# A change to a kernel

A Trainium2 kernel in raw Bass. Each change is traced through the code before it is run; then its result is given, and at the end why.

## The inputs

From the reference program:

~~~python
D_MODEL = 1024
BATCH = 1
SEQ = 256
DEPTH = 1
HEAD_DIM = 64
NSA_HEADS = 8
NSA_GROUPS = 2
NSA_REP = NSA_HEADS // NSA_GROUPS
CMP_BLOCK = 32
CMP_STRIDE = 16
CMP_HIDDEN = 256
SEL_BLOCK = 64
SEL_TOPK = 16
NSA_WINDOW = 512
NSA_QBLOCK = 128
SWA_HEADS = 8
SWA_KV_HEADS = 2
SWA_REP = SWA_HEADS // SWA_KV_HEADS
SWA_WINDOW = 128
SWA_QBLOCK = 128
D_FF = 4 * D_MODEL
NUM_BUCKETS = 32
MAX_DISTANCE = 1024
N_BIAS_HEADS = NSA_HEADS + SWA_HEADS
RMS_EPS = 1e-6
NSA_Q_DIM = NSA_HEADS * HEAD_DIM
NSA_KV_DIM = NSA_GROUPS * HEAD_DIM
SWA_Q_DIM = SWA_HEADS * HEAD_DIM
SWA_KV_DIM = SWA_KV_HEADS * HEAD_DIM
IN_SIZES = (NSA_Q_DIM,) + (NSA_KV_DIM,) * 6 + (3 * NSA_HEADS, SWA_Q_DIM, SWA_KV_DIM, SWA_KV_DIM, D_MODEL, D_MODEL)
IN_DIM = int(sum(IN_SIZES))
IN_OFFSETS = tuple(int(o) for o in np.cumsum(IN_SIZES)[:-1])
EPS = 1e-6
POOL_WINDOWS = (2, 4, 8, 16)
POOL_GROUPS = 4
POOL_WIDTH = D_MODEL // 2
POOL_GROUP_DIM = POOL_WIDTH // POOL_GROUPS
DN_HEADS = 8
CONV_WIDTH = 4
def setup_inputs(seed=0):
    out = dict(first_inputs(seed))
    for name, value in second_inputs(seed + 1).items():
        if name != "x":
            out[name + "_2"] = value
    return out
def setup_inputs(seed=0):
    import zlib
    import numpy as np
    out = dict(_drawn_inputs(seed))
    spreads = {}
    factors = {'attn_sinks': 6.288, 'dn_norm_w_2': 4.043, 'ffn_norm_w_2': 2.957}
    for name, (base, spread) in spreads.items():
        noise = np.random.default_rng([zlib.crc32(name.encode()), seed]).standard_normal(out[name].shape)
        drawn = base * np.exp(spread * noise) if base else spread * noise
        out[name] = jnp.asarray(drawn.astype(out[name].dtype))
    for name, factor in factors.items():
        out[name] = (out[name] * factor).astype(out[name].dtype)
    return out
~~~

## The kernel

This version passes the check below. Parts that the changes do not touch are left out, as marked.

~~~python
import concourse.bass as bass
from concourse import mybir
from contextlib import ExitStack
T = 256
D = 1024
UNITS = 457
class Sem:
    def __init__(self, handle):
        self.handle = handle
        self.value = 0
    def add(self, n):
        self.value += n
# ... lines 13 to 29 left out
    def do(self, fn, after=(), signal=True):
# ... lines 31 to 69 left out
def program(nc, I, out, tap=None):
# ... lines 71 to 79 left out
    with ctx:
# ... lines 81 to 85 left out
        big = sb("big", [128, 32768], F32)
# ... lines 87 to 278 left out
        def scaled_by(stat, name):
            def spread():
                tok[name] = stat.into(RSB)
            return {"hooks": {1: stat.sums, 4: spread}, "at": 4}
# ... lines 283 to 300 left out
        class Stat:
# ... lines 302 to 338 left out
            def spread(self):
                b = banks[self.bank]
                for tile in range(2):
                    t = pe.mm(b[:, T + 128 * tile:T + 128 * tile + 128],
                              RS2[:, 2 + tile:3 + tile].broadcast_to([128, 128]), ident[:, :], True, True, self.t,
                              tok["ident"], signal=True)
                return b[:, T:2 * T], t
            def into(self, dst, *after):
                rs, t = self.spread()
                a = act.act(dst, rs, AF.Copy, t, *after)
                idle[self.bank] = [a]
                return a
        tok = {}
        A = Arena(0, 32768)
        H = A.take(2048, T)
        RSA, RSB, RTMP, ACC = A.take(T), A.take(T), A.take(T), A.take(T)
        SQ4 = big[:, A.at - T:A.at + 3 * T].rearrange("p (a b) -> p a b", b=T)
        SQ = A.take(SQN * T, T)
        TMP = A.take(1024, T)
        BASE = A.at
        def unscaled(c, gain, ok, *free):
            g = gain[:, c:c + 1]
            h = act.act(XH[:, c, :], H[:, c, :], AF.Copy, ok, c_ready, *free, scale=g)
            l = dve.stt(XL[:, c, :], H[:, c, :], g, XH[:, c, :].bitcast(F32), ALU.mult, ALU.subtract, h, *free)
            return [h, l]
        def scaled_side(gain, rs_name, name, free, last=None, pace=1):
            got = tok[name] = {}
            m = {}
            free = list(free)
            while rs_name not in tok:
                yield
            for c in range(9):
                while c == 8 and last and not tok.get(last):
                    yield
                if c < 8:
                    m[c] = dve.stt(TMP[:, c % 2, :], H[:, c, :], gain[:, c:c + 1], RSB, ALU.mult, ALU.mult,
                                   tok[rs_name], got.get(c - 2))
                if c:
                    got[c - 1] = split_into(GH[:, c - 1, :], GL[:, c - 1, :], TMP[:, (c - 1) % 2, :], m[c - 1], *free,
                                            tok.get(last))
                for _ in range(pace):
                    yield
            tok[name + "_all"] = True
        s_x = [sem(f"x{i}") for i in range(4)]
        x_ok = []
        for i in range(4):
            x_ok += [sp.dma(H[:, 2 * i:2 * i + 2, :], I["xT"][:, 2 * i:2 * i + 2, :], s_x[i])] * 2
            if i < 2:
                st.fetch(i + 1)
        tok["ident"] = sp.dma(ident[:, :], I["ident"], s_ident)
        QN_QS = A.take(2048, T)
        QN, QS = QN_QS[:, 0:4, :], QN_QS[:, 4:8, :]
        KS, KW, KK = A.take(T), A.take(T), A.take(T)
        V = A.take(2 * 384, 384)
        GT = A.take(48, 24)
        SA, SB = A.take(2048, T), A.take(2048, T)
        BT = A.take(4096, T)
        KC2, VC2 = A.take(2 * 258, 258), A.take(2 * 258, 258)
        CX, CV = A.take(480, 30), A.take(480, 30)
        W1K, W1V = A.take(4096, 256), A.take(4096, 256)
        MIS = A.take(1560)
        s_l1 = sem("l1")
        POS = MIS[:, 0:32]
        W2K = MIS[:, 32:288].rearrange("p (a b) -> p a b", b=128)
        W2V = MIS[:, 288:416].rearrange("p (a b) -> p a b", b=64)
        RELB = MIS[0:32, 416:432]
        ONEH = MIS[0:32, 432:816]
        BMASK = MIS[0:16, 816:1200]
        SINK = MIS[:, 1200:1208]
        CM = MIS[:, 1208:1268].rearrange("p (a b) -> p a b", b=30)
        SEL = MIS[0:30, 1268:1396]
        HID = MIS[:, 1396:1516].rearrange("p (a b) -> p a b", b=30)
        KCT = MIS[:, 1516:1548]
        s_bias = sem("bias")
        for a, b in ((RELB, I["relb"]), (ONEH, I["oneh"]), (BMASK, I["bmask"])):
            bias_ok = sp.dma(a, b, s_bias)
        s_w1k, s_w1v = ([sem(f"{x}{j}") for j in range(4)] for x in ("w1k", "w1v"))
        Z = W1K.rearrange("p a b -> p (a b)")
        BDV = Z[:, 0:512].rearrange("p (a b) -> p a b", b=64)
        OA = Z[:, 512:1536].rearrange("p (t a b) -> p t a b", t=2, b=64)
        OB = Z[:, 1536:2560].rearrange("p (t a b) -> p t a b", t=2, b=64)
        TMPO = Z[:, 2560:3072].rearrange("p (a b) -> p a b", b=64)
        VCS = Z[0:30, 3072:3136]
        HTM = Z[0:30, 512:1024]
        PCT = [Z[:, 3136 + 128 * i:3264 + 128 * i] for i in range(2)]
        Z = W1V.rearrange("p a b -> p (a b)")
        NS_ = 4
        S = [A.take(512, T) for i in range(NS_)]
        NP_ = 4
        PTS = [Z[:, 512 * i:512 * i + 512] for i in range(NP_)]
        Z = A.take(512)
        ST = Z[:, 0:128].rearrange("p (t a b) -> p t a b", t=2, b=8)
        NM = Z[:, 128:192].rearrange("p (a b) -> p a b", b=8)
        SUM = Z[:, 192:256].rearrange("p (a b) -> p a b", b=8)
        GS = Z[:, 256:304].rearrange("p (a b) -> p a b", b=24)
        NS = Z[:, 304:312]
        HRS = Z[:, 328:330]
        W8 = Z[:, 312:328].rearrange("p (a b) -> p a b", b=8)
        Z = A.take(256)
        SC = Z.rearrange("p (t a b) -> p t a b", t=2, b=16)
        pad_ok = [dve.memset(SC[:, :, :, 15:16], 0.0), dve.memset(KCT, 0.0)]
        stat = Stat(7, 8, ring=[SQ[:, i, :] for i in range(3)] + [TMP[:, i, :] for i in range(4)])
        X = {}
        for c in range(8):
            X[c] = unscaled(c, COL["mix_pre"], x_ok[c])
            if c == 1:
                st.split(1)
            if c == 3:
                st.split(2)
                st.fetch(4)
                for a, b in ((POS, I["pos"]), (W2K, I["w2k"]), (W2V, I["w2v"]), (SINK, I["sinks"]), (CM, I["cmask"]),
                             (SEL, I["sel"])):
                    l1_ok = sp.dma(a, b, s_l1)
        st.split(3)
        for c in range(8):
            stat.add(H[:, c, :], x_ok[c])
        def bias_side():
            VB = flat(QS)[0:16, 0:384]
            b, free = take_bank(6)
            t = pe.mm(b[0:16, 0:384], RELB, ONEH, True, True, free, bias_ok, signal=True)
            t = dve.tt(VB, b[0:16, 0:384], BMASK, ALU.add, t, bias_ok)
            idle[6] = [t]
            s_w, s_r = sem("toep_w"), sem("toep_r")
            scr = nc.dram_tensor("toeplitz", [16, 16, 384], F32).ap()
            t = sp.dma(scr, VB[:, None, :].broadcast_to([16, 16, 384]), s_w, t)
            tok["vb"] = t
            for a in range(8):
                yield
                src = bass.AP(scr.tensor, 127 - 16 * a, [[383, 16], [6144, 16], [1, 256]])
                r = sp.dma(BT[16 * a:16 * a + 16, :, :], src, s_r, t)
            tok["bt"] = r
            for which, w, src, s in (("w1k", W1K, I["w1k"], s_w1k), ("w1v", W1V, I["w1v"], s_w1v)):
                for j in range(4):
                    yield
                    tok[which, j] = sp.dma(w[:, 4 * j:4 * j + 4, :], src[:, 4 * j:4 * j + 4, :], s[j])
                    yield
        def ev_kc(dst, name):
            def f(ps, t):
                a = dve.tt(dst[0:64, 0, 1:257], ps[0:64, :], RSB[0:64, :], ALU.mult, t, tok["rs1"])
                b = dve.tt(dst[64:128, 1, 0:256], ps[64:128, :], RSB[64:128, :], ALU.mult, t)
                s = sem("sw_" + name)
                sp.dma(dst[64:128, 0, 0:256], dst[0:64, 0, 1:257], s, a)
                d = sp.dma(dst[0:64, 1, 1:257], dst[64:128, 1, 0:256], s, b)
                tok[name] = [b, d]
                return b
            return f
        def ev_scale(dst, name, *after):
            def f(ps, t):
                tok[name] = dve.tt(dst, ps, RSB, ALU.mult, t, [tok[a] for a in after])
                return tok[name]
            return f
        def ev_act(dst, name, func, *after, **kw):
            def f(ps, t):
                tok[name] = act.act(dst, ps, func, t, *after, **kw)
                return tok[name]
            return f
        def compress_side():
            while "vc" not in tok:
                yield
            yield
            for src, dst, col, name in ((KC2, CX, 0, "kc"), (VC2, CV, 16, "vc")):
                v = src[:, :, 1:257].rearrange("p g (n j two) -> p g j n two", j=8, two=2)
                o = dst.rearrange("p j (g n) -> p g j n", n=15)
                for half in range(2):
                    p = POS[:, col + 8 * half:col + 8 * half + 8]
                    for g in range(2):
                        ready = dve.tt(o[:, g, 8 * half:8 * half + 8, :], v[:, g, :, half:half + 15, 0],
                                       p[:, :, None].broadcast_to([128, 8, 15]), ALU.add, tok[name], l1_ok)
                tok["x" + name] = ready
            yield
# ... lines 509 to 617 left out
        def a_bias(s):
            tile, kind, c, g, heads, q, k, v, n, run = geometry(s)
            b = banks[3 + s % 2]
            for i, h in enumerate(heads):
                init = NS[:, h:h + 1] if kind == 2 else 3e38
                t = dve.do(lambda e, o=S[s % NS_][:, i, 0:n], i0=b[:, T * i:T * i + n],
                           i1=BT[:, (8 if kind == 2 else 0) + h, T - n:T], init=init, nm=NM[:, run, h:h + 1]:
                           e.tensor_tensor_reduce(o, i0, i1, -0.125, init, ALU.add, ALU.min, nm),
                           [exps[s], tok["bt"], freed.get(s - NS_), tok["ns"] if kind == 2 else None])
            idle[3 + s % 2] = [t]
            exps[s] = t
        def a_exp(s):
            tile, kind, c, g, heads, q, k, v, n, run = geometry(s)
            for i, h in enumerate(heads):
                x = S[s % NS_][:, i, 0:n]
                t = act.act(x, x, AF.Exp, exps[s], scale=-1.0, bias=NM[:, run, h:h + 1], accum_out=SUM[:, run, h:h + 1])
            exps[s] = t
        def a_transpose(s):
            tile, kind, c, g, heads, q, k, v, n, run = geometry(s)
            i = (5, 2)[s % 2]
            b, free = take_bank(i)
            for m in range(2 * (tile + 1)):
                t = pe.tr(b[:, 128 * m:128 * m + 128], S[s % NS_][:, m // (tile + 1), 128 * (m % (tile + 1)):
                                                                 128 * (m % (tile + 1)) + 128],
                          ident[:, :], free, exps[s], tok["ident"], signal=m == 2 * tile + 1)
            freed[s] = t
            pts[s] = t
        def a_evac(s):
            tile = steps[s][0]
            i = (5, 2)[s % 2]
            w = 256 * (tile + 1)
            t = act.act(PTS[s % NP_][:, 0:w], banks[i][:, 0:w], AF.Copy, pts[s], pv.get(s - NP_), tok["w1"])
            idle[i] = [t]
            pts[s] = t
        def a_values(s):
            tile, kind, c, g, heads, q, k, v, n, run = geometry(s)
            nb = tile + 1
            i = 6 + run % 2
            free = None
            if c == 0:
                _, free = take_bank(i)
            for m, h in enumerate(heads):
                for j in range(nb):
                    t = pe.mm(banks[i][:, 64 * h:64 * h + 64], PTS[s % NP_][:, (m * nb + j) * 128:(m * nb + j) * 128 + 128],
                              V[:, j, v:v + 64], j == 0, j == nb - 1, free, pts[s], tok["v"],
                              signal=m == 1 and j == nb - 1)
            pv[s] = t
        def a_finish(s):
            tile, kind, c, g, heads, q, k, v, n, run = geometry(s)
            if c < 3:
                return
            i = 6 + run % 2
            r = ST[:, tile, 4 + kind, :]
            if kind == 2:
                e = dve.tt(W8[:, tile, :], NM[:, run, :], NS, ALU.subtract, exps[s])
                e = act.act(W8[:, tile, :], W8[:, tile, :], AF.Exp, e)
                e = dve.tt(SUM[:, run, :], SUM[:, run, :], W8[:, tile, :], ALU.add, e)
                e = dve.recip(r, SUM[:, run, :], e)
            else:
                e = dve.recip(r, SUM[:, run, :], exps[s])
                e = dve.tt(r, r, GS[:, tile, 8 + 8 * kind:16 + 8 * kind], ALU.mult, e, tok["gs"])
            o = banks[i][:, :].rearrange("p (a b) -> p a b", b=64)
            sc = r[:, :, None].broadcast_to([128, 8, 64])
            if kind == 2:
                o_ok[1] = dve.tt(OB[:, tile, :, :], o, sc, ALU.mult, pv[s], e)
                idle[i] = [o_ok[1]]
            else:
                t = dve.tt(TMPO, o, sc, ALU.mult, pv[s], e, o_ok[0])
                idle[i] = [t]
                o_ok[0] = dve.tt(OA[:, tile, :, :], OA[:, tile, :, :], TMPO, ALU.add, t)
                if kind == 0:
                    return
            later(1, lambda: to_features((OA, OB)[kind // 2], 4 * (kind // 2), tile, o_ok[kind // 2], i))
        up_in = {}
        def to_features(src, chunk0, tile, ok, i):
            b, free = take_bank(i)
            for c in range(4):
                t = pe.tr(b[:, 128 * c:128 * c + 128], src[:, tile, 2 * c:2 * c + 2, :].rearrange("p a b -> p (a b)"),
                          ident[:, :], free, ok, signal=c == 3)
            ps = b[:, :].rearrange("p (a b) -> p a b", b=128)
            ts = slice(128 * tile, 128 * tile + 128)
            r = split_into(GH[:, chunk0:chunk0 + 4, ts], GL[:, chunk0:chunk0 + 4, ts], ps, t)
            idle[i] = list(r)
            for c in range(4):
                up_in.setdefault(chunk0 + c, []).extend(r)
        turn_list = []
        s = 0
        while s < len(steps):
            m = 2 if steps[s][0] == 0 else 1
# ... lines 707 to 713 stand in the diff
            n = len(turn_list)
            for turn in range(n + len(stages) - 1):
                while (turn >= 3 and "v" not in tok) or (turn >= 5 and "oc" not in tok) or (turn >= 12 and "qs3" not in tok):
                    yield
                for ks in spread:
                    for k in ks:
                        if 0 <= turn - k < n:
                            for s in turn_list[turn - k]:
                                stages[k][0](s)
                    yield
            tok["attn"] = True
        mains[:] = [[0, 1, 2, 3], 0]
        turns[0] = 4
        sides.append(bias_side())
        tiles([ev_kc(KC2, "kc"), ev_kc(VC2, "vc"), ev_scale(KS, "ks", "rs1"), ev_scale(KW, "kw", "rs1")]
              + [ev_scale(QN[:, c, :], f"qn{c}", "rs1") for c in range(2)], xs, X, stat=stat, name="rs1")
        sides.append(compress_side())
        sides.append(compressed_side())
        for c in range(2, 4):
            tile(ev_scale(QN[:, c, :], f"qn{c}", "rs1"), xs, X)
        sides.append(attention_side())
        st.share = 448
        mains[:] = [[0, 1], 1]
        i0, i1 = 2, 0
        (b0, f0), (b1, f1) = take_bank(i0), take_bank(i1)
        half_rs = dve.ts(HRS, RS2[:, 2:4], 0.5, None, ALU.mult, None, stat.t)
        for u in range(4):
            def parts(u=u):
                v, wh, wl, h_ok, l_ok = st.take()
                for kk in range(2):
                    k = 2 * u + kk
                    w = slice(512 * kk, 512 * kk + 512)
                    for b, f, ts in ((b0, f0, slice(0, 128)), (b1, f1, slice(128, 256))):
                        pe.mm(b[:, :], XH[:, k, ts], wh[:, w], k == 0, False, f if u == 0 else None, h_ok, X[k])
                        pe.mm(b[:, :], XL[:, k, ts], wh[:, w], False, False)
                        t = pe.mm(b[:, :], XH[:, k, ts], wl[:, w], False, k == 7, l_ok, signal=kk == 1)
                        yield
                st.done[v] = tok["tm"] = t
            def ev(u=u):
                if u < 3:
                    return
                r = []
                for tile, (b, i) in enumerate(((b0, i0), (b1, i1))):
                    r += [act.act(V[:, tile, :], b[:, 0:384], AF.Copy, tok["tm"], stat.t, scale=RS2[:, 2 + tile:3 + tile]),
                          act.act(GT[:, tile, :], b[:, 384:408], AF.Tanh, tok["tm"], half_rs,
                                  scale=HRS[:, tile:tile + 1])]
                    idle[i] = r[-2:]
                tok["gs"] = dve.ts(GS, GT, 1.0, 0.5, ALU.add, ALU.mult, r)
                tok["v"] = r
            unit(parts(), ev)
        def ev_gate(dst, name):
            def f(ps, t):
                r = dve.tt(dst, ps, RSB, ALU.mult, t)
                def tanh():
                    tok[name] = act.act(dst, dst, AF.Tanh, r, scale=0.5)
                later(1, tanh)
                return r
            return f
        tile(ev_scale(KK, "kk", "rs1"), xs, X)
        for c in range(4):
            tile(ev_scale(QS[:, c, :], f"qs{c}", "rs1", "vb"), xs, X)
        for c in range(8):
            tile(ev_gate(SA[:, c, :], f"ga{c}"), xs, X)
        for c in range(8):
            tile(ev_gate(SB[:, c, :], f"gb{c}"), xs, X)
        flush()
        tok["x_read"] = st.done[st.v]
        Y = QN_QS
        YB = [flat(TMP[:, 2 * n:2 * n + 2, :]) for n in range(2)]
        y_ok, merged = {}, {}
        def up_tile(i, chunk0, evac):
            bi = main_bank()
            b, free = take_bank(bi)
            end = {}
            def ev():
                idle[bi] = [evac(i, b, end["t"])]
            unit(products([b[:, 0:T], b[:, T:2 * T]], free, gs, up_in, nk=4, k0=chunk0, end=end), ev)
        def up_a(i, b, t):
            g = flat(SA[:, 2 * i:2 * i + 2, :])
            merged[i] = dve.stt(g, g, 1.0, b[:, :], ALU.add, ALU.mult, t, [tok[f"ga{c}"] for c in (2 * i, 2 * i + 1)])
# ... lines 794 to 834 left out
        def turn(y, gain, gain_next, x_free, soon_=True, scale=None):
# ... lines 836 to 839 left out
            rs, t = stat.spread()
# ... lines 841 to 1954 left out
~~~

## The check

Each version is built for the chip and then run in the instruction-level simulator with its race detector on. The run must end, and the outputs must be finite and agree with the reference within bounds. A version can fail by a data race, a semaphore race, a deadlock, NaN or inf, wrong values, a read of memory that it has not written, or a refusal by the build. The simulator fills memory that was never written with NaN and refuses most reads of bytes that still belong to an earlier tile.

## Change 1, to the kernel above

~~~diff
--- before.py
+++ after.py
@@ -707,7 +707,7 @@
             turn_list.append(list(range(s, s + m)))
             s += m
         stages = [[a_scores], [a_bias], [a_exp], [a_transpose], [a_evac], [a_values], [a_finish]]
-        spread = ((4, 5), (2, 3), (1,), (6, 0))
+        spread = ((1, 4), (5,), (2, 3), (6, 0))
         def attention_side():
             while "qn3" not in tok or "kw" not in tok or "bt" not in tok:
                 yield
~~~

### Trace

1. The one hunk rewrites `spread` from `((4, 5), (2, 3), (1,), (6, 0))` to `((1, 4), (5,), (2, 3), (6, 0))`. Emission order within a turn goes from 4,5,2,3,1,6,0 to 1,4,5,2,3,6,0, still with four yields. Stage 1 is `a_bias` (reads banks 3 and 4, writes `S[s % NS_]` and `NM`). It now precedes `a_evac`, `a_values`, `a_exp` and `a_transpose`. No shape, bank number or allocation changes.

2. All seven stages still appear once. Stage k at turn `turn` handles `turn_list[turn - k]`, so one step's own stages still fall in successive turns: `a_bias` of entry j at turn j+1, `a_exp` at j+2, `a_transpose` at j+3. `exps[s]` is therefore written by scores, bias and exp in the right sequence. That chain is intact.

3. Do banks 3 and 4 still work? `a_bias` reads `banks[3 + s % 2]` and sets `idle[3 + s % 2] = [t]`. The next `a_scores` is stage 0, emitted last in the turn in both orders, so bias of entry j at turn j+1 still comes before scores of entry j+1 at that turn. The body of `a_scores` is left out, but this relative order is unchanged, which closes the point.

4. Does `a_evac` against `pv.get(s - NP_)` change? Evac and values keep their 4 then 5 order. For pairs, evac of entry j runs at turn j+4, and values of entry j-2 at turn j+3, already recorded. No new gap here.

5. Is the reuse of `S` still guarded? `NS_ = 4`, and bias waits `freed.get(s - NS_)`, evaluated when the call is emitted. `a_transpose` writes `freed[s] = t`. If the dictionary has no entry yet, `.get` yields None and no wait is made.

6. Turn lists: `m = 2 if steps[s][0] == 0 else 1`, so tile 0 steps go in pairs. The construction of `steps` is left out, but `c` runs to 3 (`if c < 3: return`), so a tile 0 run has four steps, two pairs. If it starts with tile 0: entry 0 is [0,1], entry 1 is [2,3], and entry 2 begins with s=4, paired or single.

7. First trips. Turn 0: scores 0,1. Turn 1: bias 0,1 (freed of -4, -3 absent, properly so), scores 2,3. Turn 2: bias 2,3, exp 0,1, scores 4. Turn 3, old order: exp 2,3, transpose 0,1 (sets `freed[0]`, `freed[1]`), then bias 4 waits `freed[0]`. Turn 3, new order: bias 4 first, `freed.get(0)` is None; transpose 0 is emitted afterwards.

8. Bias 4 writes `S[0][:, i, 0:n]`, the bytes that exp 0 rewrites in place and transpose 0 reads. Does something else order them? Bias 4 waits `exps[4]`, the scores of step 4, plus `tok["bt"]` and perhaps `tok["ns"]`. Scores 4 were emitted on TensorE in turn 2, ahead of transpose 0 in turn 3; matmuls complete in program order per the Trainium skill's TensorE page, so that wait cannot imply transpose 0. Nor can scores 4 have waited for a token not yet made.

9. Reverse direction: does transpose 0 wait for bias 4? Its waits are `free` of bank 5, `exps[0]` from ScalarE, and `tok["ident"]`. None names bias 4. So a VectorE write and a TensorE read of `S[0]` have no ordering.

10. Does another arrangement of `steps` escape? With singles the distance from s-4 to s is four entries, so transposes at turn j-1 precede bias at j+1. After singles 4..7 come pairs [8,9], [10,11]: step 7 is two entries before step 11, giving the same turn and a missing `freed[7]`. Consecutive pairs are always two entries apart. Every order with two adjacent pairs meets it.

11. Weighing: no wait cycle is added, since each wait still names only a token already made. The overwritten probabilities could also give wrong values, yet the unordered access on `S` is present by construction of the tokens and the race detector meets it first. Forecast: a data race between `a_bias` of a later step and `a_exp`/`a_transpose` of the step four earlier.

Verdict before the run: it fails with a data race (chance of passing: 4 in 100).

### Result

The version failed with a data race.

~~~text
RaceCondition: Single-core race (core 0)
WRITE(big) without proper synchronization with prior op READ(big) which is PE instruction #318, but this WRITE is only synchronized with PE instructions through #295.
Prior Instruction I-2670 :  PE Matmult out=[dt.float32@bank5_set:[[512, 128], [1, 128]]] in=[dt.float32@ident_set:[[128, 128], [1, 128]], dt.float32@big_set+28432:[[32768, 128], [1, 128]]] start_tensor_calc=True stop_tensor_calc=True is_transpose=True tile_size=(128, 128) tile_position=(0, 0) 
Current Instruction I-17676 : DVE TENSOR_TENSOR_REDUCE_ADD_MIN out=[dt.float32@big_set+28432:[[32768, 128], [1, 128]], dt.float32@big_set+30616:[[32768, 128], [1, 1]]] in=[dt.float32@bank3_set:[[512, 128], [1, 128]], dt.float32@big_set+12720:[[32768, 128], [1, 128]], 300000000000000000000000000000000000000, -0.125] isa_opcode=174 verify=True op_name=TENSOR_TENSOR_REDUCE_ADD_MIN rd1_en=True subdim=0 shape=CustomDveShape.TTSS imm2=0.0 row=1 perf_max=0 stateful=False 
~~~

## Trying a fix

Step 7 found it: `big_set+28432` is `S[0]`, and NM column 30616 means run 1, head 0. Bias 4's write reaches only PE #295, missing transpose #318. `freed` must be recorded first; 4, 3, 1 does so after `a_evac` releases banks, without moving arena tiles.

~~~diff
--- before.py
+++ after.py
@@ -708,5 +708,5 @@
             s += m
         stages = [[a_scores], [a_bias], [a_exp], [a_transpose], [a_evac], [a_values], [a_finish]]
-        spread = ((1, 4), (5,), (2, 3), (6, 0))
+        spread = ((4, 3, 1), (5,), (2,), (6, 0))
         def attention_side():
             while "qn3" not in tok or "kw" not in tok or "bt" not in tok:
~~~

Bias of entry j now follows the transposes of entry j-2 in the same turn, so `freed[s - 4]` exists for pairs and singles. Evacuation still precedes the next transposes on banks 5 and 2, and exp results come from the previous turn, so no wait cycle appears. Bias stays ahead of values and exp. The remaining risk is a left-out side using those banks between yields; it looks small, as no allocation moves. Chance of passing: 88 in 100.

The patched version passed the check.

The run confirms that the reordered stages remove the reported race with no second fault in the simulator; the patched version was not run on a chip. The patch cures the fault: bias again takes a real wait from `freed`. It gives up the change's order of bias ahead of evacuation and transposes, but keeps bias ahead of values and exp. The forecast's view of the left-out sides as a small risk was a guess, and its claim that no wait cycle appears rested in part on the left-out bodies of `do`, `take_bank` and `a_scores`; only the run settles both.

## Why change 1 failed

A slot guard read from a dictionary at emission orders something only if the releasing stage has been emitted already. Before the change, group `(2, 3)` came ahead of `(1,)`, so each reused slot's transpose token was there to find. That rule comes from the printed code, where `freed.get(s - NS_)` yields None before `a_transpose` has stored its token, and the message shows the effect. The Trainium skill's page The Big Picture calls unsynchronised access to the same memory by parallel engines a real hazard. A chip could transpose overwritten probabilities; not run.

The trace in hindsight. The forecast before the run was right, by the real cause. Step 7 decided it, with the missing `freed[0]` in turn 3; steps 8 and 9 showed that no other printed wait orders the pair. One sentence of step 10 is false: it says that consecutive pairs are two entries apart, but they are one entry apart; among pairs it is a step and the fourth before it that lie two entries apart, and its conclusion stands. Steps 6 and 10 leaned on the unseen order of `steps`, and step 3 on the unseen body of `a_scores`. The message bears out the first: the racing write belongs to run 1 with 128 columns, so very likely tile 0, and run 0 must have been in pairs, since with singles there the lookup would have found `freed[0]`. The exp 0 of step 9 is not in the message: turn 3 is held until `tok["v"]` is set, and the `dve.ts` into `GS` emitted just before that waits for ScalarE activations later than exp 0, so bias 4 follows exp 0 in both versions.

To carry over. When pipeline stages are re-ordered within a turn and their waits are dictionary lookups made at emission, check for each slot reuse that the releasing stage is emitted before the lookup, or that another wait orders the reuse, counting paired entries rather than steps.
